# A change to a kernel

A Trainium2 kernel in Tile for eight cores. Each change is traced through the code before it is run; then its result is given, and at the end why.

## The inputs

From the reference program:

~~~python
D_MODEL = 1024
BATCH = 1
SEQ = 1024
DEPTH = 1
GRID_W = 64
HG_HEADS = 4
HG_DK = 128
HG_DV = 128
HG_W = HG_HEADS * HG_DK
HG_CHUNK = 64
AT_HEADS = 8
AT_KV_HEADS = 2
AT_GROUP = AT_HEADS // AT_KV_HEADS
AT_HD = 64
AT_W = AT_HEADS * AT_HD
AT_KV_W = AT_KV_HEADS * AT_HD
Q_BLOCK = 128
ROPE_THETA = 10000.0
ROPE_AXIS_DIM = AT_HD // 2
D_FF = 2816
CONV_W = 3
EPS = 1e-6
IN_SIZES = (HG_W, HG_W, HG_W, HG_W, HG_W,
            AT_W, AT_KV_W, AT_KV_W,
            D_MODEL, D_MODEL)
D_IN = int(sum(IN_SIZES))
IN_SPLITS = tuple(int(v) for v in np.cumsum(IN_SIZES)[:-1])
kernel_name = "hybrid_hgrn2_gqa2drope_convffn_encoder"
_first_inputs = setup_float32
_narrow_inputs = setup_float32
~~~

The reference program's inputs, by name, type and shape, before any split over the cores:

~~~text
x: bfloat16 [1, 1024, 1024]
norm1_g: bfloat16 [1, 1024]
w_in: bfloat16 [1, 1024, 5376]
hg_lb_fwd: bfloat16 [2, 512]
hg_lb_bwd: bfloat16 [2, 512]
hg_onorm_g: bfloat16 [1, 128]
q_norm_g: bfloat16 [1, 64]
k_norm_g: bfloat16 [1, 64]
w_branch_a: bfloat16 [1, 512, 1024]
w_branch_b: bfloat16 [1, 512, 1024]
w_out: bfloat16 [1, 1024, 1024]
norm2_g: bfloat16 [1, 1024]
w_up: bfloat16 [1, 1024, 5632]
conv_w: bfloat16 [1, 3, 5632]
conv_b: bfloat16 [1, 5632]
w_down: bfloat16 [1, 2816, 1024]
~~~

## The kernel

This version passes the check below.

~~~python
from contextlib import ExitStack
import ml_dtypes
import numpy as np
import concourse.bass as bass
from concourse import mybir
BF = mybir.dt.bfloat16
FH = mybir.dt.float16
F32 = mybir.dt.float32
U8 = mybir.dt.uint8
AF = mybir.ActivationFunctionType
OP = mybir.AluOpType
AX = mybir.AxisListType
EPS = 1e-6
GROUPS = [list(range(8))]
def input_shard_spec():
    return {}
def _tables():
    bf = ml_dtypes.bfloat16
    eye = np.eye(128, dtype=np.float32)
    perm = np.stack([eye, eye[::-1]]).astype(bf)
    pos = np.arange(1024)
    inv = 10000.0 ** (-np.arange(0, 32, 2, dtype=np.float32) / 32.0)
    trig = []
    for d in range(2):
        t = pos if d == 0 else 1023 - pos
        cols = []
        for p in (t // 64, t % 64):
            ang = p.astype(np.float32)[:, None] * inv[None, :]
            cols.append((np.cos(ang), np.sin(ang)))
        cos = np.concatenate([cols[0][0], cols[0][0], cols[1][0], cols[1][0]], axis=1)
        sin = np.concatenate([-cols[0][1], cols[0][1], -cols[1][1], cols[1][1]], axis=1)
        cs = np.stack([cos, sin], axis=1)
        trig.append(cs.reshape(8, 128, 128).transpose(1, 0, 2).reshape(128, 1024))
    trig = np.stack(trig).astype(np.float16)
    hm = np.ones((8, 130), np.float32)
    hm[0, 0] = 0
    hm[7, 129] = 0
    core = np.concatenate([hm, (np.arange(8) % 2)[:, None].astype(np.float32)], axis=1).astype(bf)
    p = np.arange(128)
    amask = ((p[:, None] <= p[None, :]) & (p[:, None] // 64 == p[None, :] // 64)).astype(np.uint8)
    return perm, trig, core, amask
def kernel(tc, ins, outs):
    nc = tc.nc
    out = outs[0]
    pid = nc.partition_id()
    dirv = pid % 2
    head = pid // 2
    kvh = pid // 4
    perm_np, trig_np, core_np, amask_np = _tables()
    perm_d = nc.inline_tensor(perm_np, "c_perm")
    trig_d = nc.inline_tensor(trig_np, "c_trig")
    core_d = nc.inline_tensor(core_np, "c_core")
    amask_d = nc.inline_tensor(amask_np, "c_amask")
    x = ins["x"][0]
    w_in = ins["w_in"][0]
    w_up = ins["w_up"][0]
    w_down = ins["w_down"][0]
    V, S, G, T, Y = nc.vector, nc.scalar, nc.gpsimd, nc.tensor, nc.sync
    with ExitStack() as es:
        P = es.enter_context(tc.sbuf_pool(name="P", bufs=1))
        W = es.enter_context(tc.sbuf_pool(name="W", bufs=10))
        esP = ExitStack()
        PS = esP.enter_context(tc.psum_pool(name="PS", bufs=1))
        NB = {"s1": 2, "s2": 2, "pv": 1, "b1": 2, "gx": 1}
        def bank(shape, name="pb", tag="b1"):
            return PS.tile(shape, F32, name=name, tag=tag, bufs=NB[tag])
        esA = ExitStack()
        A = esA.enter_context(tc.sbuf_pool(name="A", bufs=1))
        esX = ExitStack()
        X = esX.enter_context(tc.sbuf_pool(name="X", bufs=1))
        perm = P.tile([128, 128], BF, name="perm")
        ident = P.tile([128, 128], BF, name="ident")
        S.dma_start(out=perm[:], in_=perm_d[bass.ds(dirv, 1), :, :].rearrange("a p f -> p (a f)"))
        S.dma_start(out=ident[:], in_=perm_d[0])
        nident = P.tile([128, 128], BF, name="nident")
        xt = [X.tile([128, 1024], BF, name="xt%d" % i) for i in range(8)]
        win = X.tile([128, 8, 576], BF, name="win")
        def xload(i):
            Y.dma_start(out=xt[i][:], in_=x[bass.ds((dirv * (7 - 2 * i) + i) * 128, 128), :])
        def wcols(dst0, off, n):
            Y.dma_start(out=win[:, :, dst0:dst0 + n],
                        in_=w_in[:, bass.ds(off, n)].rearrange("(k p) c -> p k c", p=128))
        for i in range(4):
            xload(i)
        wcols(256, 2560 + pid * 64, 64)
        wcols(320, 3072 + kvh * 64, 64)
        wcols(384, 512 + head * 128, 128)
        wcols(512, 3200 + kvh * 64, 64)
        for i in range(4, 8):
            xload(i)
        wcols(0, 1024 + dirv * 512 + head * 128, 128)
        xo = X.tile([128, 1024], BF, name="xo")
        xh = X.tile([2, 1024], BF, name="xh")
        Y.dma_start(out=xo[:], in_=x[bass.ds(pid * 128, 128), :])
        Y.dma_start(out=xh[0:1, :], in_=x[bass.ds((pid * 128 + 1023) % 1024, 1), :])
        Y.dma_start(out=xh[1:2, :], in_=x[bass.ds((pid * 128 + 128) % 1024, 1), :])
        wcols(128, head * 128, 128)
        vrow = P.tile([128, 3, 128], BF, name="vrow")
        V.memset(vrow[0:32, 0, :], 0.0)
        epsc = P.tile([128, 1], F32, name="epsc")
        V.memset(epsc[:], EPS)
        S.dma_start(out=vrow[0:8, 0, :], in_=ins["norm1_g"][0].rearrange("(r f) -> r f", f=128))
        S.preload_act_table_set("natural_log_exp_and_others")
        G.dma_start(out=vrow[16:18, 0, :], in_=ins["hg_lb_fwd"][:, bass.ds(head * 128, 128)])
        G.dma_start(out=vrow[18:20, 0, :], in_=ins["hg_lb_bwd"][:, bass.ds(head * 128, 128)])
        G.dma_start(out=vrow[20:21, 0, :], in_=ins["hg_onorm_g"][:, :])
        G.dma_start(out=vrow[8:16, 0, :], in_=ins["norm2_g"][0].rearrange("(r f) -> r f", f=128))
        gqk = P.tile([128, 2, 64], BF, name="gqk")
        G.dma_start(out=gqk[:, 0, :], in_=ins["q_norm_g"][0:1, :].to_broadcast([128, 64]))
        G.dma_start(out=gqk[:, 1, :], in_=ins["k_norm_g"][0:1, :].to_broadcast([128, 64]))
        trig = A.tile([128, 8, 2, 64], FH, name="trig")
        G.dma_start(out=trig[:], in_=trig_d[bass.ds(dirv, 1), :, :].rearrange("a p (t c d) -> p (a t) c d", t=8, c=2))
        corec = P.tile([128, 131], BF, name="corec")
        G.dma_start(out=corec[:], in_=core_d[bass.ds(pid, 1), :].to_broadcast([128, 131]))
        amask = P.tile([128, 128], U8, name="amask")
        G.dma_start(out=amask[:], in_=amask_d[:, :])
        G.dma_start(out=vrow[0:44, 1, :], in_=ins["conv_w"][0, 0].rearrange("(r f) -> r f", f=128))
        G.dma_start(out=vrow[44:88, 1, :], in_=ins["conv_w"][0, 1].rearrange("(r f) -> r f", f=128))
        G.dma_start(out=vrow[0:44, 2, :], in_=ins["conv_w"][0, 2].rearrange("(r f) -> r f", f=128))
        G.dma_start(out=vrow[44:88, 2, :], in_=ins["conv_b"][0].rearrange("(r f) -> r f", f=128))
        def wtile():
            return W.tile([128, 4096], BF, name="wt", tag="wt")
        gp = []
        for i in range(5):
            t = wtile()
            tv = t[:].rearrange("p (k c) -> p k c", k=8)
            c0 = (2048, 4352, 4864, 3328, 3840)[i]
            Y.dma_start(out=tv, in_=w_in[:, c0:c0 + 512].rearrange("(k p) c -> p k c", p=128))
            gp.append(tv)
        wa = wtile()[:].rearrange("p (k c) -> p k c", k=4)
        Y.dma_start(out=wa, in_=ins["w_branch_a"][0].rearrange("(k p) c -> p k c", p=128))
        wb = wtile()[:].rearrange("p (k c) -> p k c", k=4)
        Y.dma_start(out=wb, in_=ins["w_branch_b"][0].rearrange("(k p) c -> p k c", p=128))
        wo = []
        for o in range(2):
            t = wtile()[:].rearrange("p (k c) -> p k c", k=4)
            Y.dma_start(out=t, in_=ins["w_out"][0][o * 512:(o + 1) * 512, :].rearrange("(k p) c -> p k c", p=128))
            wo.append(t)
        wu, wd = [None] * 11, [None] * 6
        def load_up(i, t):
            t = t.rearrange("p (k g c) -> p k g c", k=8, g=2)
            for g in range(2):
                c0 = g * 2816 + i * 256
                Y.dma_start(out=t[:, :, g, :], in_=w_up[:, c0:c0 + 256].rearrange("(k p) c -> p k c", p=128))
            wu[i] = t
        def load_down(i, t):
            n = 4 if i < 5 else 2
            t = t.rearrange("p (k c) -> p k c", k=4)
            Y.dma_start(out=t[:, 0:n], in_=w_down[i * 512:i * 512 + n * 128, :].rearrange("(k p) c -> p k c", p=128))
            wd[i] = t
        ffn_order = []
        for i in range(6):
            ffn_order += [(load_up, 2 * i)] + ([(load_up, 2 * i + 1)] if i < 5 else []) + [(load_down, i)]
        onesm = P.tile([128, 128], BF, name="onesm")
        G.memset(onesm[:], 1.0 / 1024)
        onesh = P.tile([128, 128], BF, name="onesh")
        G.memset(onesh[:], 1.0 / 128)
        rmask = A.tile([128, 1024], BF, name="rmask")
        G.memset(rmask[:], 1.0)
        G.memset(rmask[:].rearrange("p (n c) -> p n c", c=64)[:, :, 0:1], 0.0)
        def rsqrt(dst, src, scale=1.0):
            S.activation(dst, src, AF.Ln, scale=scale, bias=epsc[:])
            S.activation(dst, dst, AF.Exp, scale=-0.5)
        uT = P.tile([128, 8, 1024], FH, name="uT", tag="uT")
        stat = A.tile([128, 16], F32, name="stat")
        permr = A.tile([128, 8, 128], FH, name="permr")
        vec = P.tile([128, 24], F32, name="vec")
        g1c, g2c, onc = vec[:, 0:8], vec[:, 8:16], vec[:, 20:21]
        corf = P.tile([128, 131], F32, name="corf")
        hmask, dflag = corf[:, 0:130], corf[:, 130:131]
        lbd = P.tile([128, 8], F32, name="lbd")
        lb, omlb, nomlb = lbd[:, 4:5], lbd[:, 5:6], lbd[:, 6:7]
        sg = A.tile([128, 1024], F32, name="sg", tag="sg")
        qh = A.tile([128, 1024], BF, name="qh")
        tok = A.tile([128, 8, 384], FH, name="tok")
        G.memset(tok[:, :, 320:384], 1.0)
        def sq_act(i):
            jk = A.tile([128, 1024], BF, name="jka", tag="ep")
            S.activation(jk[:], xt[i][:], AF.Square, accum_out=stat[:, i:i + 1])
        def sq_dve(i):
            jk = A.tile([128, 1024], BF, name="jkv", tag="en")
            V.scalar_tensor_tensor(out=jk[:], in0=xt[i][:], scalar=1.0, in1=xt[i][:],
                                   op0=OP.mult, op1=OP.mult, accum_out=stat[:, i:i + 1])
        def rs(i, n):
            rsqrt(stat[:, 8 + i:8 + i + n], stat[:, i:i + n], 1.0 / 1024)
            for ii in range(i, i + n):
                V.tensor_scalar(out=permr[:, ii, :], in0=perm[:], scalar1=stat[:, 8 + ii:9 + ii], scalar2=None, op0=OP.mult)
        def tr(hf):
            for k in range(8):
                pt = bank([128, 512], "tps", "s1" if k % 2 else "s2")
                for q in range(4):
                    T.matmul(pt[:, q * 128:(q + 1) * 128], lhsT=xt[hf * 4 + q][:, k * 128:(k + 1) * 128],
                             rhs=permr[:, hf * 4 + q, :], start=True, stop=True)
                dst = uT[:, k, hf * 512:(hf + 1) * 512]
                if k % 2 == 0:
                    S.activation(dst, pt[:], AF.Copy, scale=g1c[:, k:k + 1])
                else:
                    V.tensor_scalar(out=dst, in0=pt[:], scalar1=g1c[:, k:k + 1], scalar2=None, op0=OP.mult)
        def tokproj(i):
            pp = bank([128, 320], "pp")
            for k in range(8):
                T.matmul(pp[:], lhsT=uT[:, k, i * 128:(i + 1) * 128], rhs=win[:, k, 256:576], start=(k == 0), stop=(k == 7))
            S.activation(tok[:, i, 0:320], pp[:], AF.Copy)
        def proj(hf, w0, tag):
            pf = bank([128, 512], "pf", tag)
            for k in range(8):
                T.matmul(pf[:], lhsT=win[:, k, w0:w0 + 128], rhs=uT[:, k, hf * 512:(hf + 1) * 512],
                         start=(k == 0), stop=(k == 7))
            return pf
        def sigmoid_exp(dst, src, tmp, scale=-1.0):
            S.activation(tmp, src, AF.Exp, scale=scale)
            S.activation(tmp, tmp, AF.Ln, bias=1.0)
            S.activation(dst, tmp, AF.Exp, scale=-1.0)
        gl = A.tile([128, 1024], F32, name="gl", tag="gl")
        xT = P.tile([128, 8, 130], BF, name="xT")
        uO = P.tile([128, 8, 130], FH, name="uO")
        sqo = X.tile([128, 8, 130], BF, name="sqo")
        ro = X.tile([128, 130], FH, name="ro")
        rof = X.tile([128, 130], F32, name="rof")
        cvec = P.tile([128, 176], F32, name="cvec")
        cwc = [cvec[:, 0:44], cvec[:, 44:88], cvec[:, 88:132]]
        cbc = cvec[:, 132:176]
        def own_tr(q):
            pt = bank([128, 4, 128], "xtp", "s2" if q else "s1")
            for j in range(4):
                k = q * 4 + j
                T.matmul(pt[:, j, :], lhsT=xo[:, k * 128:(k + 1) * 128], rhs=ident[:], start=True, stop=True)
            V.tensor_copy(out=xT[:, q * 4:q * 4 + 4, 1:129], in_=pt[:])
        def own_halo():
            pt = bank([128, 8, 2], "xhp", "gx")
            for k in range(8):
                T.matmul(pt[:, k, :], lhsT=xh[0:2, k * 128:(k + 1) * 128], rhs=ident[0:2, 0:2], start=True, stop=True)
            V.tensor_copy(out=xT[:, :, 0:130:129], in_=pt[:])
        cg = A.tile([128, 8, 2, 64], FH, name="cg")
        sgn = A.tile([128, 8, 2, 64], FH, name="sgn")
        for c in range(2):
            G.tensor_tensor(out=cg[:, :, c, :], in0=trig[:, :, 0, :],
                            in1=gqk[:, c:c + 1, :].to_broadcast([128, 8, 64]), op=OP.mult)
            for ax in range(2):
                for hh in range(2):
                    d0 = ax * 32 + hh * 16
                    s0 = ax * 32 + (1 - hh) * 16
                    G.tensor_tensor(out=sgn[:, :, c, d0:d0 + 16], in0=trig[:, :, 1, d0:d0 + 16],
                                    in1=gqk[:, c:c + 1, s0:s0 + 16].to_broadcast([128, 8, 16]), op=OP.mult)
        G.tensor_scalar(out=nident[:], in0=ident[:], scalar1=-1.0, scalar2=None, op0=OP.mult)
        qT = A.tile([128, 1024], FH, name="qT")
        kT = A.tile([128, 1024], FH, name="kT")
        G.memset(qT[64:128, :], 0.0)
        G.memset(kT[64:128, :], 0.0)
        G.memset(kT[64:65, :], 1.0)
        qk_t = {}
        def qk_sum(hf):
            qk = tok[:, hf * 4:hf * 4 + 4, 0:128]
            qsq = A.tile([128, 4, 128], BF, name="qsq", tag="qsq", bufs=2)
            V.tensor_tensor(out=qsq[:], in0=qk, in1=qk, op=OP.mult)
            qms = A.tile([128, 8], F32, name="qms", tag="qms", bufs=2)
            V.tensor_reduce(out=qms[:], in_=qsq[:].rearrange("p t (c d) -> p (t c) d", d=64), axis=AX.X, op=OP.add)
            qk_t[hf] = qms
        def qk_rms(hf):
            rsqrt(qk_t[hf][:], qk_t[hf][:], 1.0 / 64)
        def qk_rope(hf):
            ts = slice(hf * 4, hf * 4 + 4)
            qk = tok[:, ts, 0:128]
            qm2 = qk_t[hf][:].rearrange("p (t c) -> p t c", c=2)
            qn = A.tile([128, 4, 128], FH, name="qn", tag="qn", bufs=2)
            V.tensor_tensor(out=qn[:].rearrange("p t (c d) -> p t c d", d=64),
                            in0=qk.rearrange("p t (c d) -> p t c d", d=64),
                            in1=qm2.unsqueeze(3).to_broadcast([128, 4, 2, 64]), op=OP.mult)
            r1 = A.tile([128, 4, 128], FH, name="r1", tag="r1", bufs=2)
            V.tensor_tensor(out=r1[:], in0=qn[:], in1=cg[:, ts].rearrange("p t c d -> p t (c d)"), op=OP.mult)
            r2 = A.tile([128, 4, 128], FH, name="r2", tag="qsq", bufs=2)
            qn5 = qn[:].rearrange("p t (x h d) -> p (t x) h d", h=2, d=16)
            r25 = r2[:].rearrange("p t (x h d) -> p (t x) h d", h=2, d=16)
            sg5 = sgn[:, ts].rearrange("p t c (x h d) -> p (t c x) h d", h=2, d=16)
            for hh in range(2):
                V.tensor_tensor(out=r25[:, :, hh, :], in0=qn5[:, :, 1 - hh, :], in1=sg5[:, :, hh, :], op=OP.mult)
            qr = A.tile([128, 4, 128], FH, name="qr", tag="qn", bufs=2)
            V.tensor_tensor(out=qr[:], in0=r1[:], in1=r2[:], op=OP.add)
            qk_t[hf] = qr
        def qk_tr(hf, c):
            pt = bank([64, 512], "qkp", "s1" if c else "s2")
            for j in range(4):
                T.matmul(pt[:, j * 128:(j + 1) * 128], lhsT=qk_t[hf][:, j, c * 64:(c + 1) * 64], rhs=ident[:],
                         start=True, stop=True)
            S.activation((kT if c else qT)[0:64, hf * 512:(hf + 1) * 512], pt[:], AF.Copy,
                         scale=1.0 if c else 0.125)
        kk = A.tile([128, 1024], BF, name="kk")
        bc = A.tile([128, 1024], F32, name="bc")
        b3 = bc[:].rearrange("p (n c) -> p n c", c=64)
        al = A.tile([128, 16], F32, name="al")
        kd = A.tile([128, 1024], BF, name="kd")
        qd = A.tile([128, 1024], BF, name="qd")
        sq_ = A.tile([128, 1024], F32, name="sq_", tag="sg")
        graw = P.tile([128, 20, 130], BF, name="graw")
        gsig = P.tile([128, 20, 130], BF, name="gsig")
        og = P.tile([128, 4, 130], BF, name="og")
        with tc.manual_schedule(engines={mybir.EngineType.Activation, mybir.EngineType.DVE, mybir.EngineType.PE}):
            sq_act(0)
            sq_dve(1)
            sq_act(2)
            vps = bank([128, 32], "vps", "gx")
            T.matmul(vps[:, 0:32], lhsT=vrow[0:32, 0, :], rhs=ident[0:32, 0:32], start=True, stop=True)
            sq_dve(3)
            V.tensor_copy(out=vec[:], in_=vps[:, 0:24])
            rs(0, 4)
            tr(0)
            sq_act(4)
            sq_dve(5)
            tokproj(0)
            tokproj(1)
            sq_act(6)
            sq_dve(7)
            rs(4, 4)
            tokproj(2)
            V.tensor_copy(out=corf[:], in_=corec[:])
            V.tensor_sub(out=lbd[:, 0:1], in0=vec[:, 16:17], in1=vec[:, 17:18])
            V.tensor_sub(out=lbd[:, 1:2], in0=vec[:, 18:19], in1=vec[:, 19:20])
            V.tensor_sub(out=lbd[:, 2:3], in0=lbd[:, 1:2], in1=lbd[:, 0:1])
            V.scalar_tensor_tensor(out=lbd[:, 4:5], in0=lbd[:, 2:3], scalar=dflag, in1=lbd[:, 0:1], op0=OP.mult, op1=OP.add)
            V.tensor_scalar(out=lbd[:, 5:6], in0=lbd[:, 4:5], scalar1=-1.0, scalar2=None, op0=OP.mult)
            sigmoid_exp(lbd[:, 4:6], lbd[:, 4:6], lbd[:, 0:2])
            f0 = proj(0, 0, "pv")
            tr(1)
            tokproj(3)
            V.tensor_scalar(out=lbd[:, 6:7], in0=lbd[:, 5:6], scalar1=-1.0, scalar2=None, op0=OP.mult)
            S.activation(gl[:, 0:512], f0[:], AF.Exp, scale=-1.0)
            f1 = proj(1, 0, "gx")
            qk_sum(0)
            qk_rms(0)
            S.activation(gl[:, 512:1024], f1[:], AF.Exp, scale=-1.0)
            qk_rope(0)
            S.activation(gl[:], gl[:], AF.Ln, bias=1.0)
            tokproj(4)
            S.activation(sg[:], gl[:], AF.Exp, scale=-1.0)
            G.tensor_scalar(out=kk[:], in0=sg[:], scalar1=nomlb, scalar2=omlb, op0=OP.mult, op1=OP.add)
            tokproj(5)
            own_tr(0)
            S.activation(gl[:], sg[:], AF.Ln, scale=omlb, bias=lb)
            own_tr(1)
            tokproj(6)
            own_halo()
            V.tensor_tensor_scan(out=bc[:], data0=rmask[:], data1=gl[:], initial=0.0, op0=OP.mult, op1=OP.add)
            G.tensor_tensor(out=sqo[:], in0=xT[:], in1=xT[:], op=OP.mult)
            G.tensor_tensor(out=uO[:], in0=xT[:], in1=g1c.unsqueeze(2).to_broadcast([128, 8, 130]), op=OP.mult)
            tokproj(7)
            qk_tr(0, 1)
            qk_tr(0, 0)
            q0 = proj(0, 128, "pv")
            qk_sum(1)
            qk_rms(1)
            bm = A.tile([128, 16, 64], F32, name="bm", tag="gl")
            V.tensor_tensor(out=bm[:], in0=b3, in1=b3[:, :, 31:32].to_broadcast([128, 16, 64]), op=OP.subtract)
            qk_rope(1)
            V.tensor_tensor(out=al[:, 0:15].unsqueeze(2), in0=bm[:, 0:15, 63:64], in1=b3[:, 1:16, 31:32], op=OP.add)
            ep = A.tile([128, 1024], BF, name="ep", tag="ep")
            en = A.tile([128, 1024], BF, name="en", tag="en")
            bmf = bm[:].rearrange("p n c -> p (n c)")
            S.activation(en[:], bmf, AF.Exp, scale=-1.0)
            q1 = proj(1, 128, "gx")
            V.tensor_tensor(out=kd[:], in0=kk[:], in1=en[:], op=OP.mult)
            ps = bank([128, 130], "rpso", "b1")
            for k in range(8):
                T.matmul(ps[:], lhsT=onesm[:], rhs=sqo[:, k, :], start=(k == 0), stop=(k == 7))
            S.activation(rof[:], ps[:], AF.Ln, bias=epsc[:])
            S.activation(ro[:], rof[:], AF.Exp, scale=-0.5)
            S.activation(sq_[:, 0:512], q0[:], AF.Exp, scale=-1.0)
            qk_tr(1, 1)
            qk_tr(1, 0)
            V.tensor_tensor(out=uO[:], in0=uO[:], in1=ro[:].unsqueeze(1).to_broadcast([128, 8, 130]), op=OP.mult)
            S.activation(sq_[:, 512:1024], q1[:], AF.Exp, scale=-1.0)
            S.activation(sq_[:], sq_[:], AF.Ln, bias=1.0)
            S.activation(sq_[:], sq_[:], AF.Exp, scale=-1.0)
            S.activation(al[:, 0:15], al[:, 0:15], AF.Exp)
        esX.close()
        PT = esA.enter_context(tc.sbuf_pool(name="PT", bufs=1))
        SIG0 = 12
        def gate_units():
            n = 0
            for i in range(5):
                for c2 in range(2):
                    pg = bank([128, 2, 130], "pg", ("s2", "s2", "gx", "pv", "gx", "gx", "b1", "gx", "b1", "gx")[n])
                    for j in range(2):
                        c = c2 * 2 + j
                        for k in range(8):
                            T.matmul(pg[:, j, :], lhsT=gp[i][:, k, c * 128:(c + 1) * 128], rhs=uO[:, k, :],
                                     start=(k == 0), stop=(k == 7))
                        if j == 0:
                            yield
                    g0 = (0, 12, 16, 4, 8)[i] + c2 * 2
                    if n < SIG0 // 2:
                        S.activation(graw[:, g0:g0 + 2, :], pg[:], AF.Copy)
                    else:
                        S.activation(gsig[:, g0:g0 + 2, :], pg[:], AF.Sigmoid)
                    n += 1
                    yield
        units = gate_units()
        def fill(n=1):
            for _ in range(n):
                next(units, None)
        nmx = PT.tile([128, 2, 8], F32, name="nmx")
        nmb = PT.tile([128, 8], FH, name="nmb")
        aT = PT.tile([64, 1026], BF, name="aT")
        G.memset(aT[:, 0:1026:1025], 0.0)
        rden = PT.tile([64, 1024], F32, name="rden")
        def smax(i, hf):
            ps = bank([128, 512], "smax", "s1")
            T.matmul(ps[:], lhsT=qT[:, i * 128:(i + 1) * 128],
                     rhs=kT[:, hf * 512:(hf + 1) * 512], start=True, stop=True)
            V.tensor_reduce(out=nmx[:, hf, i:i + 1], in_=ps[:], axis=AX.X, op=OP.max)
        def putmax(hq):
            ts = slice(hq * 4, hq * 4 + 4)
            V.tensor_tensor(out=nmb[:, ts], in0=nmx[:, 0, ts], in1=nmx[:, 1, ts], op=OP.max)
            pm = bank([128, 512], "pm", "s2")
            for j in range(4):
                i = hq * 4 + j
                T.matmul(pm[64:65, j * 128:(j + 1) * 128], lhsT=nmb[:, i:i + 1], rhs=nident[:], start=True, stop=True)
            S.activation(qT[64:65, hq * 512:(hq + 1) * 512], pm[64:65, :], AF.Copy)
        def sexp(hq, kt):
            ps = bank([128, 512], "sexp", "s2")
            T.matmul(ps[:], lhsT=kT[:, kt * 128:(kt + 1) * 128], rhs=qT[:, hq * 512:(hq + 1) * 512], start=True, stop=True)
            pe = PT.tile([128, 512], FH, name="pe", tag="pe", bufs=6)
            S.activation(pe[:], ps[:], AF.Exp)
            return pe
        def pvmm(pv, kt, pe):
            T.matmul(pv[:], lhsT=tok[:, kt, 256:384], rhs=pe[:], start=(kt == 0), stop=(kt == 7))
        def attdiv(hq, pv):
            sl = slice(hq * 512, (hq + 1) * 512)
            S.activation(rden[:, sl], pv[64:128, :], AF.Ln)
            e = S.activation(rden[:, sl], rden[:, sl], AF.Exp, scale=-1.0)
            V.tensor_tensor(out=aT[:, 1 + hq * 512:1 + (hq + 1) * 512], in0=pv[0:64, :], in1=rden[:, sl], op=OP.mult)
            return e.ins
        kdT = PT.tile([128, 8, 128], BF, name="kdT")
        asb = PT.tile([128, 8, 128], BF, name="asb")
        tn = PT.tile([128, 16, 128], BF, name="tn")
        oT = PT.tile([128, 1026], BF, name="oT")
        G.memset(asb[:], 0.0)
        G.memset(oT[:, 0:1026:1025], 0.0)
        def kdt(q):
            pt = bank([128, 4, 128], "kdp")
            for j in range(4):
                i = q * 4 + j
                T.matmul(pt[:, j, :], lhsT=kd[:, i * 128:(i + 1) * 128], rhs=ident[:], start=True, stop=True)
            S.activation(kdT[:, q * 4:q * 4 + 4, :], pt[:], AF.Copy)
        def intra(q):
            pa = bank([128, 4, 128], "pa")
            for j in range(4):
                sl = slice((q * 4 + j) * 128, (q * 4 + j + 1) * 128)
                T.matmul(pa[:, j, :], lhsT=kd[:, sl], rhs=qd[:, sl], start=True, stop=True)
            V.copy_predicated(out=asb[:, q * 4:q * 4 + 4, :], mask=amask[:].unsqueeze(1).to_broadcast([128, 4, 128]), data=pa[:])
        pu = {}
        def umm(q):
            for o in range(2):
                pu[q, o] = bank([128, 4, 128], "pu%d" % o)
            for j in range(8):
                n = q * 8 + j
                if n < 15:
                    hp = (n % 2) * 64
                    T.matmul(pu[q, n % 2][:, j // 2, :], lhsT=kdT[hp:hp + 64, n // 2, :], rhs=tok[hp:hp + 64, n // 2, 128:256],
                             start=True, stop=True)
        wsts = []
        def state(n):
            wst = PT.tile([128, 128], F32, name="wst", tag="wst", bufs=5)
            src = pu[n // 8, n % 2][:, (n % 8) // 2, :]
            if n == 0:
                V.tensor_copy(out=wst[:], in_=src)
            else:
                V.scalar_tensor_tensor(out=wst[:], in0=wsts[-1][:], scalar=al[:, n - 1:n], in1=src,
                                       op0=OP.mult, op1=OP.add)
            if n % 2:
                G.tensor_scalar(out=tn[:, n + 1, :], in0=wst[:], scalar1=al[:, n:n + 1], scalar2=None, op0=OP.mult)
            else:
                S.activation(tn[:, n + 1, :], wst[:], AF.Copy, scale=al[:, n:n + 1])
            wsts.append(wst)
        def omm(hf):
            po = bank([128, 512], "po")
            for j in range(4):
                i = hf * 4 + j
                T.matmul(po[:, j * 128:(j + 1) * 128], lhsT=tok[:, i, 128:256], rhs=asb[:, i, :],
                         start=(j == 0), stop=False, skip_group_check=True)
            for j in range(8):
                n = hf * 8 + j
                if n:
                    T.matmul(po[:, j * 64:(j + 1) * 64], lhsT=tn[:, n, :], rhs=qd[:, n * 64:(n + 1) * 64],
                             start=False, stop=(j == 7), skip_group_check=True)
            if hf:
                V.tensor_copy(out=oT[:, 1 + hf * 512:1 + (hf + 1) * 512], in_=po[:])
            else:
                S.activation(oT[:, 1 + hf * 512:1 + (hf + 1) * 512], po[:], AF.Copy)
        snd = P.tile([128, 8, 130], BF, name="snd")
        recv = P.tile([128, 8, 130], BF, name="recv")
        sndb = P.tile([64, 8, 130], BF, name="sndb")
        recvb = P.tile([64, 8, 130], BF, name="recvb")
        def put(sn, src, i, eng):
            slot = dirv * (7 - 2 * i) + i
            eng.tensor_copy(out=sn[:, bass.ds(slot, 1), :], in_=src[:, i * 128:i * 128 + 130].unsqueeze(1))
        with tc.manual_schedule(engines={mybir.EngineType.PE, mybir.EngineType.DVE}):
            kdt(0)
            kdt(1)
            S.activation(ep[:], bmf, AF.Exp)
            fill(2)
            for i in range(4):
                smax(i, 0)
                smax(i, 1)
                if i < 2:
                    V.tensor_tensor(out=qh[:, i * 512:(i + 1) * 512], in0=(q0, q1)[i][:], in1=sq_[:, i * 512:(i + 1) * 512], op=OP.mult)
                if i == 1:
                    G.tensor_tensor(out=qd[:], in0=qh[:], in1=ep[:], op=OP.mult)
                fill(1)
            putmax(0)
            smax(4, 0)
            smax(4, 1)
            fill(2)
            pv = bank([128, 512], "pv0", "pv")
            pes = []
            for kt in range(8):
                pes.append(sexp(0, kt))
                if kt < 6:
                    smax(5 + kt // 2, kt % 2)
                if kt == 5:
                    putmax(1)
                if kt:
                    pvmm(pv, kt - 1, pes[kt - 1])
                if kt == 1:
                    umm(0)
                if 2 <= kt < 6:
                    state(kt - 2)
            state(4)
            state(5)
            pvmm(pv, 7, pes[7])
            attdiv(0, pv)
            state(6)
            state(7)
            vps = bank([128, 176], "vps2", "gx")
            T.matmul(vps[:, 0:88], lhsT=vrow[0:88, 1, :], rhs=ident[0:88, 0:88], start=True, stop=True)
            T.matmul(vps[:, 88:176], lhsT=vrow[0:88, 2, :], rhs=ident[0:88, 0:88], start=True, stop=True)
            S.activation(cvec[:], vps[:], AF.Copy)
            pv = bank([128, 512], "pv1", "pv")
            pes = []
            for kt in range(8):
                pes.append(sexp(1, kt))
                if kt == 1:
                    umm(1)
                    for n in range(8, 15):
                        state(n)
                if kt:
                    pvmm(pv, kt - 1, pes[kt - 1])
                if kt == 2:
                    intra(0)
                if kt == 4:
                    intra(1)
                if kt == 6:
                    omm(0)
                if kt in (3, 5):
                    fill(2)
            pvmm(pv, 7, pes[7])
            omm(1)
            for i in range(3):
                put(sndb, aT, i, V)
            for i in range(4, 8):
                put(snd, oT, i, V)
            last_exp = attdiv(1, pv)
            for i in range(3, 8):
                put(sndb, aT, i, V)
            with tc.issue_after(last_exp), tc.manual_schedule(engines={mybir.EngineType.Activation}):
                S.activation(gsig[:, 0:4, :], graw[:, 0:4, :], AF.Sigmoid)
                S.activation(gsig[:, 12:20, :], graw[:, 12:20, :], AF.Sigmoid)
                fill(8)
                S.preload_act_table_set("natural_log_exp_and_others")
        for i in range(4):
            put(snd, oT, i, G)
        with tc.collective(replica_groups=GROUPS, shared_outs=[recv[:], recvb[:]], sems=2) as cc:
            incs = [cc.remote_dma_broadcast_einops(rc[:], sn[:], remote_sem=sem, rearrange="R p S f -> S p R f")
                    for sn, rc, sem in ((snd, recv, cc.sems[0]), (sndb, recvb, cc.sems[1]))]
            for rc, sem, inc in zip((recv, recvb), cc.sems, incs):
                cc.wait_inc(sem, inc, acquire=[rc[:]])
        esA.close()
        esP.close()
        PS = es.enter_context(tc.psum_pool(name="PB", bufs=1))
        NB = {"b1": 5, "gx": 1, "pd": 2}
        ut2 = P.tile([128, 2, 4096], BF, name="ut2", tag="uT")
        W2 = es.enter_context(tc.sbuf_pool(name="W2", bufs=5))
        gate_dma = P.tile([64, 8], BF, name="gate_dma")
        with tc.manual_schedule(engines={mybir.EngineType.SP}):
            for i, (ld, a) in enumerate(ffn_order):
                if i == 7:
                    Y.dma_start(out=gate_dma[:], in_=recvb[:, :, 0])
                if i < 2:
                    ld(a, ut2[:, i, :])
                elif 8 <= i < 13:
                    ld(a, W2.tile([128, 4096], BF, name="wt2", tag="wt2")[:])
                else:
                    ld(a, wtile()[:])
        B = es.enter_context(tc.sbuf_pool(name="B", bufs=1))
        with tc.manual_schedule(engines={mybir.EngineType.Activation, mybir.EngineType.DVE, mybir.EngineType.PE}):
            V.scalar_tensor_tensor(out=og[:], in0=graw[:, 0:4, :], scalar=onc, in1=gsig[:, 0:4, :], op0=OP.mult, op1=OP.mult)
            oh = B.tile([128, 4, 130], BF, name="oh")
            rv = recv[:].rearrange("p (h d) f -> p h d f", d=2)
            V.tensor_tensor(out=oh[:], in0=rv[:, :, 0, 0:130], in1=rv[:, :, 1, 129::-1], op=OP.add)
            sga, sgb = gsig[:, 4:12, :], gsig[:, 12:20, :]
            ohg = B.tile([128, 4, 130], BF, name="ohg")
            V.tensor_tensor(out=ohg[:], in0=oh[:], in1=og[:], op=OP.mult)
            rb = B.tile([128, 4, 130], BF, name="rb")
            rbv = recvb[:].rearrange("p (h d) f -> p h d f", d=2)
            V.tensor_copy(out=rb[0:64, :, :], in_=rbv[:, :, 0, :])
            V.tensor_copy(out=rb[64:128, :, :], in_=rbv[:, :, 1, 129::-1])
            osq = B.tile([128, 4, 130], BF, name="osq")
            S.activation(osq[:], oh[:], AF.Square)
            ors = B.tile([128, 4, 130], F32, name="ors")
            oa = B.tile([128, 4, 130], BF, name="oa")
            for q in range(2):
                ps = bank([128, 2, 130], "ops")
                T.matmul(ps[:], lhsT=onesh[:], rhs=osq[:, q * 2:q * 2 + 2, :], start=True, stop=True)
                rsqrt(ors[:, q * 2:q * 2 + 2, :], ps[:])
            mT = B.tile([128, 8, 130], BF, name="mT")
            tbs = []
            for c2 in range(4):
                pb_ = bank([128, 2, 130], "yb")
                for j in range(2):
                    c = c2 * 2 + j
                    for k in range(4):
                        T.matmul(pb_[:, j, :], lhsT=wb[:, k, c * 128:(c + 1) * 128], rhs=rb[:, k, :],
                                 start=(k == 0), stop=(k == 3))
                tb = B.tile([128, 2, 130], F32, name="tb", tag="tb", bufs=4)
                V.tensor_tensor(out=tb[:], in0=pb_[:], in1=sgb[:, c2 * 2:c2 * 2 + 2, :], op=OP.mult)
                tbs.append(tb)
            V.tensor_tensor(out=oa[:], in0=ohg[:], in1=ors[:], op=OP.mult)
            for c2 in range(4):
                pa_ = bank([128, 2, 130], "ya")
                for j in range(2):
                    c = c2 * 2 + j
                    for k in range(4):
                        T.matmul(pa_[:, j, :], lhsT=wa[:, k, c * 128:(c + 1) * 128], rhs=oa[:, k, :],
                                 start=(k == 0), stop=(k == 3))
                ta = B.tile([128, 2, 130], F32, name="ta", tag="ta", bufs=2)
                V.tensor_tensor(out=ta[:], in0=pa_[:], in1=sga[:, c2 * 2:c2 * 2 + 2, :], op=OP.mult)
                V.tensor_tensor(out=mT[:, c2 * 2:c2 * 2 + 2, :], in0=ta[:], in1=tbs[c2][:], op=OP.add)
            x2 = B.tile([128, 8, 130], F32, name="x2")
            x2b = B.tile([128, 8, 128], BF, name="x2b")
            hn = B.tile([128, 8, 130], FH, name="hn")
            sq2 = B.tile([128, 8, 130], BF, name="sq2")
            rp = bank([128, 130], "rp", "gx")
            for c2 in range(4):
                ps = bank([128, 2, 130], "wo")
                for j in range(2):
                    c = c2 * 2 + j
                    for k in range(8):
                        T.matmul(ps[:, j, :], lhsT=wo[k // 4][:, k % 4, c * 128:(c + 1) * 128], rhs=mT[:, k, :],
                                 start=(k == 0), stop=(k == 7))
                cs = slice(c2 * 2, c2 * 2 + 2)
                V.tensor_tensor(out=x2[:, cs, :], in0=ps[:], in1=xT[:, cs, :], op=OP.add)
                S.activation(sq2[:, cs, :], x2[:, cs, :], AF.Square)
                G.tensor_tensor(out=hn[:, cs, :], in0=x2[:, cs, :], in1=g2c[:, cs].unsqueeze(2).to_broadcast([128, 2, 130]), op=OP.mult)
                G.tensor_copy(out=x2b[:, cs, :], in_=x2[:, cs, 1:129])
            for k in range(8):
                T.matmul(rp[:], lhsT=onesm[:], rhs=sq2[:, k, :], start=(k == 0), stop=(k == 7))
            rf = B.tile([128, 130], F32, name="rf")
            rsqrt(rf[:], rp[:])
            rh = B.tile([128, 130], FH, name="rh")
            V.tensor_tensor(out=rh[:], in0=rf[:], in1=hmask, op=OP.mult)
            for q in range(2):
                V.tensor_tensor(out=hn[:, q * 4:q * 4 + 4, :], in0=hn[:, q * 4:q * 4 + 4, :],
                                in1=rh[:].unsqueeze(1).to_broadcast([128, 4, 130]), op=OP.mult)
            S.preload_act_table_set("silu_and_others")
        hh_ = B.tile([128, 22, 128], BF, name="hh")
        pd = [bank([128, 512], "pd%d" % hf, "pd") for hf in range(2)]
        COLS = ((0, 512), (512, 256), (768, 256))
        def down(j, piece):
            c0, n = COLS[piece]
            T.matmul(pd[c0 // 512][:, c0 % 512:c0 % 512 + n], lhsT=hh_[:, j, :], rhs=wd[j // 4][:, j % 4, c0:c0 + n],
                     start=False, stop=(j == 21), skip_group_check=True)
        cv, ups = {}, {}
        def up(j):
            ps = bank([128, 2, 130], "up")
            for g in (1, 0):
                for k in range(8):
                    T.matmul(ps[:, g, :], lhsT=wu[j // 2][:, k, g, (j % 2) * 128:(j % 2) * 128 + 128], rhs=hn[:, k, :],
                             start=(k == 0), stop=(k == 7))
            ups[j] = ps
        def conv(j):
            ps = ups.pop(j)
            a, b = {}, {}
            for g in (1, 0):
                ct = g * 22 + j
                a[g] = B.tile([128, 128], F32, name="c0", tag="c0", bufs=4)
                S.activation(a[g][:], ps[:, g, 0:128], AF.Identity, scale=cwc[0][:, ct:ct + 1], bias=cbc[:, ct:ct + 1])
            for t in (1, 2):
                for g in (1, 0):
                    ct = g * 22 + j
                    b[g] = B.tile([128, 128], F32, name="c%d" % t, tag="c%d" % t, bufs=4)
                    V.scalar_tensor_tensor(out=b[g][:], in0=ps[:, g, t:t + 128], scalar=cwc[t][:, ct:ct + 1], in1=a[g][:],
                                           op0=OP.mult, op1=OP.add)
                    a[g] = b[g]
            cv[j] = a
        def gate(j):
            c = cv.pop(j)
            sl_ = B.tile([128, 128], F32, name="sl_", tag="sl_", bufs=3)
            S.activation(sl_[:], c[1][:], AF.Silu)
            G.tensor_tensor(out=hh_[:, j, :], in0=c[0][:], in1=sl_[:], op=OP.mult)
        osb = B.tile([128, 1024], BF, name="osb")
        everyt = P.tile([128, 8192], BF, name="every", tag="uT")
        outv = out[0].rearrange("(r p) f -> p r f", p=128)
        with tc.manual_schedule(engines={mybir.EngineType.PE, mybir.EngineType.DVE, mybir.EngineType.Activation}):
            for j in range(22):
                up(j)
                conv(j)
                if j == 1:
                    for hf in range(2):
                        for c in range(4):
                            T.matmul(pd[hf][:, c * 128:(c + 1) * 128], lhsT=x2b[:, hf * 4 + c, :], rhs=ident[:],
                                     start=(c == 0), stop=False, skip_group_check=True)
                if j >= 1:
                    gate(j - 1)
                if j >= 3:
                    down(j - 3, 0)
            gate(21)
            down(19, 0)
            for j in range(12):
                down(j, 1)
            for j in (20, 21):
                down(j, 0)
            S.activation(osb[:, 0:512], pd[0][:], AF.Copy)
            for j in range(12, 22):
                down(j, 1)
            V.tensor_copy(out=osb[:, 512:768], in_=pd[1][:, 0:256])
            for j in range(22):
                down(j, 2)
            S.activation(osb[:, 768:1024], pd[1][:, 256:512], AF.Copy)
        ehs = [everyt[:, c0 * 8:(c0 + n) * 8].rearrange("p (r f) -> p r f", r=8) for c0, n in COLS]
        with tc.collective(replica_groups=GROUPS, shared_outs=ehs, sems=3) as cc:
            incs = [cc.remote_dma_broadcast_einops(eh, osb[:, c0:c0 + n], remote_sem=sem, repeat="R p f -> S p R f")
                    for (c0, n), eh, sem in zip(COLS, ehs, cc.sems)]
            for eh, sem, inc in zip(ehs, cc.sems, incs):
                cc.wait_inc(sem, inc, acquire=[eh])
        for (c0, n), eh in zip(COLS, ehs):
            Y.dma_start(out=outv[:, :, c0:c0 + n], in_=eh)
~~~

## The check

Each version is built for the chip and then run in the instruction-level simulator with its race detector on. The run must end, and the outputs must be finite and agree with the reference within bounds. A version can fail by a data race, a semaphore race, a deadlock, NaN or inf, wrong values, a read of memory that it has not written, or a refusal by the build. The simulator fills memory that was never written with NaN and refuses most reads of bytes that still belong to an earlier tile. Tile gives a tile its slot at its first write; tiles of one tag take their slots in the order in which the code first writes them, while other ready work may be reordered; a deadlock over slots is found when the kernel is built. The race detector takes semaphore waits and drains, with what follows from them, as order. Queue order serves between TensorE's matmuls and transposes, except in the row-tile case below; on another engine it does not order a compute instruction's write after an earlier compute instruction's read, whatever the distance. It also counts as data races, when nothing orders them, two engines on one PSUM bank and 32-partition quadrant, reads included; two matmuls from different row tiles of one tiling mode into one bank and quadrant; and two Pool instructions in which different Q7 cores both read or both write the same 16 partitions, the cores being counted from each operand's start partition. A wait on an engine's compute instruction covers its earlier compute instructions. Most reads of SBUF or PSUM bytes last written under another tensor's name are refused, padding included.

## Change 1, to the kernel above

~~~diff
--- before.py
+++ after.py
@@ -278,7 +278,7 @@
             V.tensor_tensor(out=qr[:], in0=r1[:], in1=r2[:], op=OP.add)
             qk_t[hf] = qr
         def qk_tr(hf, c):
-            pt = bank([64, 512], "qkp", "s1" if c else "s2")
+            pt = bank([64, 512], "qkp", "s2" if hf or not c else "s1")
             for j in range(4):
                 T.matmul(pt[:, j * 128:(j + 1) * 128], lhsT=qk_t[hf][:, j, c * 64:(c + 1) * 64], rhs=ident[:],
                          start=True, stop=True)
@@ -294,6 +294,13 @@
         graw = P.tile([128, 20, 130], BF, name="graw")
         gsig = P.tile([128, 20, 130], BF, name="gsig")
         og = P.tile([128, 4, 130], BF, name="og")
+        nmx = A.tile([128, 2, 8], F32, name="nmx")
+        kd2 = A.tile([128, 1024], BF, name="kd2")
+        def smax(i, hf):
+            ps = bank([128, 512], "smax", "s1")
+            T.matmul(ps[:], lhsT=qT[:, i * 128:(i + 1) * 128],
+                     rhs=kT[:, hf * 512:(hf + 1) * 512], start=True, stop=True)
+            V.tensor_reduce(out=nmx[:, hf, i:i + 1], in_=ps[:], axis=AX.X, op=OP.max)
         with tc.manual_schedule(engines={mybir.EngineType.Activation, mybir.EngineType.DVE, mybir.EngineType.PE}):
             sq_act(0)
             sq_dve(1)
@@ -339,6 +346,10 @@
             own_tr(1)
             tokproj(6)
             own_halo()
+            vps = bank([128, 176], "vps2", "gx")
+            T.matmul(vps[:, 0:88], lhsT=vrow[0:88, 1, :], rhs=ident[0:88, 0:88], start=True, stop=True)
+            T.matmul(vps[:, 88:176], lhsT=vrow[0:88, 2, :], rhs=ident[0:88, 0:88], start=True, stop=True)
+            S.activation(cvec[:], vps[:], AF.Copy)
             V.tensor_tensor_scan(out=bc[:], data0=rmask[:], data1=gl[:], initial=0.0, op0=OP.mult, op1=OP.add)
             G.tensor_tensor(out=sqo[:], in0=xT[:], in1=xT[:], op=OP.mult)
             G.tensor_tensor(out=uO[:], in0=xT[:], in1=g1c.unsqueeze(2).to_broadcast([128, 8, 130]), op=OP.mult)
@@ -346,6 +357,8 @@
             qk_tr(0, 1)
             qk_tr(0, 0)
             q0 = proj(0, 128, "pv")
+            smax(0, 0)
+            smax(1, 0)
             qk_sum(1)
             qk_rms(1)
             bm = A.tile([128, 16, 64], F32, name="bm", tag="gl")
@@ -358,27 +371,31 @@
             S.activation(en[:], bmf, AF.Exp, scale=-1.0)
             q1 = proj(1, 128, "gx")
             V.tensor_tensor(out=kd[:], in0=kk[:], in1=en[:], op=OP.mult)
+            S.activation(al[:, 0:15], al[:, 0:15], AF.Exp)
+            G.tensor_tensor(out=kd2[:, 0:960].rearrange("p (n c) -> p n c", c=64), in0=kd[:, 0:960].rearrange("p (n c) -> p n c", c=64),
+                            in1=al[:, 0:15].unsqueeze(2).to_broadcast([128, 15, 64]), op=OP.mult)
             ps = bank([128, 130], "rpso", "b1")
             for k in range(8):
                 T.matmul(ps[:], lhsT=onesm[:], rhs=sqo[:, k, :], start=(k == 0), stop=(k == 7))
             S.activation(rof[:], ps[:], AF.Ln, bias=epsc[:])
             S.activation(ro[:], rof[:], AF.Exp, scale=-0.5)
-            S.activation(sq_[:, 0:512], q0[:], AF.Exp, scale=-1.0)
+            smax(2, 0)
+            smax(3, 0)
             qk_tr(1, 1)
             qk_tr(1, 0)
             V.tensor_tensor(out=uO[:], in0=uO[:], in1=ro[:].unsqueeze(1).to_broadcast([128, 8, 130]), op=OP.mult)
+            S.activation(sq_[:, 0:512], q0[:], AF.Exp, scale=-1.0)
             S.activation(sq_[:, 512:1024], q1[:], AF.Exp, scale=-1.0)
             S.activation(sq_[:], sq_[:], AF.Ln, bias=1.0)
             S.activation(sq_[:], sq_[:], AF.Exp, scale=-1.0)
-            S.activation(al[:, 0:15], al[:, 0:15], AF.Exp)
         esX.close()
         PT = esA.enter_context(tc.sbuf_pool(name="PT", bufs=1))
-        SIG0 = 12
+        SIG0 = 8
         def gate_units():
             n = 0
             for i in range(5):
                 for c2 in range(2):
-                    pg = bank([128, 2, 130], "pg", ("s2", "s2", "gx", "pv", "gx", "gx", "b1", "gx", "b1", "gx")[n])
+                    pg = bank([128, 2, 130], "pg", ("s2", "s2", "gx", "pv", "gx", "s2", "s2", "b1", "s2", "b1")[n])
                     for j in range(2):
                         c = c2 * 2 + j
                         for k in range(8):
@@ -397,19 +414,14 @@
         def fill(n=1):
             for _ in range(n):
                 next(units, None)
-        nmx = PT.tile([128, 2, 8], F32, name="nmx")
         nmb = PT.tile([128, 8], FH, name="nmb")
         aT = PT.tile([64, 1026], BF, name="aT")
         G.memset(aT[:, 0:1026:1025], 0.0)
         rden = PT.tile([64, 1024], F32, name="rden")
-        def smax(i, hf):
-            ps = bank([128, 512], "smax", "s1")
-            T.matmul(ps[:], lhsT=qT[:, i * 128:(i + 1) * 128],
-                     rhs=kT[:, hf * 512:(hf + 1) * 512], start=True, stop=True)
-            V.tensor_reduce(out=nmx[:, hf, i:i + 1], in_=ps[:], axis=AX.X, op=OP.max)
-        def putmax(hq):
+        def maxrow(hq):
             ts = slice(hq * 4, hq * 4 + 4)
             V.tensor_tensor(out=nmb[:, ts], in0=nmx[:, 0, ts], in1=nmx[:, 1, ts], op=OP.max)
+        def putmax(hq):
             pm = bank([128, 512], "pm", "s2")
             for j in range(4):
                 i = hq * 4 + j
@@ -437,42 +449,41 @@
         G.memset(oT[:, 0:1026:1025], 0.0)
         def kdt(q):
             pt = bank([128, 4, 128], "kdp")
-            for j in range(4):
+            n = 3 if q else 4
+            for j in range(n):
                 i = q * 4 + j
-                T.matmul(pt[:, j, :], lhsT=kd[:, i * 128:(i + 1) * 128], rhs=ident[:], start=True, stop=True)
-            S.activation(kdT[:, q * 4:q * 4 + 4, :], pt[:], AF.Copy)
+                T.matmul(pt[:, j, :], lhsT=kd2[:, i * 128:(i + 1) * 128], rhs=ident[:], start=True, stop=True)
+            if q:
+                T.matmul(pt[0:64, 3, :], lhsT=kd2[:, 896:960], rhs=ident[:], start=True, stop=True)
+                S.activation(kdT[0:64, 7, :], pt[0:64, 3, :], AF.Copy)
+            S.activation(kdT[:, q * 4:q * 4 + n, :], pt[:, 0:n, :], AF.Copy)
         def intra(q):
-            pa = bank([128, 4, 128], "pa")
+            pa = bank([128, 4, 128], "pa", "b1" if q else "pv")
+            pas.append(pa)
             for j in range(4):
                 sl = slice((q * 4 + j) * 128, (q * 4 + j + 1) * 128)
                 T.matmul(pa[:, j, :], lhsT=kd[:, sl], rhs=qd[:, sl], start=True, stop=True)
-            V.copy_predicated(out=asb[:, q * 4:q * 4 + 4, :], mask=amask[:].unsqueeze(1).to_broadcast([128, 4, 128]), data=pa[:])
-        pu = {}
+        def amsk(q):
+            V.copy_predicated(out=asb[:, q * 4:q * 4 + 4, :], mask=amask[:].unsqueeze(1).to_broadcast([128, 4, 128]), data=pas[q][:])
+        pu, pas = {}, []
         def umm(q):
             for o in range(2):
-                pu[q, o] = bank([128, 4, 128], "pu%d" % o)
+                pu[q, o] = bank([128, 4, 128], "pu%d" % o, "s1" if q else "b1")
             for j in range(8):
                 n = q * 8 + j
                 if n < 15:
                     hp = (n % 2) * 64
                     T.matmul(pu[q, n % 2][:, j // 2, :], lhsT=kdT[hp:hp + 64, n // 2, :], rhs=tok[hp:hp + 64, n // 2, 128:256],
                              start=True, stop=True)
-        wsts = []
         def state(n):
-            wst = PT.tile([128, 128], F32, name="wst", tag="wst", bufs=5)
             src = pu[n // 8, n % 2][:, (n % 8) // 2, :]
             if n == 0:
-                V.tensor_copy(out=wst[:], in_=src)
+                V.tensor_copy(out=tn[:, 1, :], in_=src)
             else:
-                V.scalar_tensor_tensor(out=wst[:], in0=wsts[-1][:], scalar=al[:, n - 1:n], in1=src,
+                V.scalar_tensor_tensor(out=tn[:, n + 1, :], in0=tn[:, n, :], scalar=al[:, n:n + 1], in1=src,
                                        op0=OP.mult, op1=OP.add)
-            if n % 2:
-                G.tensor_scalar(out=tn[:, n + 1, :], in0=wst[:], scalar1=al[:, n:n + 1], scalar2=None, op0=OP.mult)
-            else:
-                S.activation(tn[:, n + 1, :], wst[:], AF.Copy, scale=al[:, n:n + 1])
-            wsts.append(wst)
         def omm(hf):
-            po = bank([128, 512], "po")
+            po = bank([128, 512], "po", "s1" if hf else "b1")
             for j in range(4):
                 i = hf * 4 + j
                 T.matmul(po[:, j * 128:(j + 1) * 128], lhsT=tok[:, i, 128:256], rhs=asb[:, i, :],
@@ -494,66 +505,70 @@
             slot = dirv * (7 - 2 * i) + i
             eng.tensor_copy(out=sn[:, bass.ds(slot, 1), :], in_=src[:, i * 128:i * 128 + 130].unsqueeze(1))
         with tc.manual_schedule(engines={mybir.EngineType.PE, mybir.EngineType.DVE}):
+            def qmul(i):
+                V.tensor_tensor(out=qh[:, i * 512:(i + 1) * 512], in0=(q0, q1)[i][:], in1=sq_[:, i * 512:(i + 1) * 512], op=OP.mult)
+            S.activation(ep[:], bmf, AF.Exp)
+            smax(0, 1)
+            smax(1, 1)
+            fill(1)
+            smax(2, 1)
+            fill(1)
+            smax(3, 1)
+            maxrow(0)
             kdt(0)
+            fill(1)
+            smax(4, 0)
+            putmax(0)
+            smax(4, 1)
+            qmul(0)
+            fill(1)
             kdt(1)
-            S.activation(ep[:], bmf, AF.Exp)
-            fill(2)
-            for i in range(4):
-                smax(i, 0)
-                smax(i, 1)
-                if i < 2:
-                    V.tensor_tensor(out=qh[:, i * 512:(i + 1) * 512], in0=(q0, q1)[i][:], in1=sq_[:, i * 512:(i + 1) * 512], op=OP.mult)
-                if i == 1:
-                    G.tensor_tensor(out=qd[:], in0=qh[:], in1=ep[:], op=OP.mult)
-                fill(1)
-            putmax(0)
-            smax(4, 0)
-            smax(4, 1)
-            fill(2)
             pv = bank([128, 512], "pv0", "pv")
             pes = []
             for kt in range(8):
                 pes.append(sexp(0, kt))
                 if kt < 6:
                     smax(5 + kt // 2, kt % 2)
-                if kt == 5:
-                    putmax(1)
+                if kt == 2:
+                    qmul(1)
+                    G.tensor_tensor(out=qd[:], in0=qh[:], in1=ep[:], op=OP.mult)
                 if kt:
                     pvmm(pv, kt - 1, pes[kt - 1])
-                if kt == 1:
+                if kt == 6:
                     umm(0)
-                if 2 <= kt < 6:
-                    state(kt - 2)
-            state(4)
-            state(5)
+                    maxrow(1)
+                    putmax(1)
+                    state(0)
+                    state(1)
+            umm(1)
             pvmm(pv, 7, pes[7])
+            state(2)
+            state(3)
+            fill(2)
             attdiv(0, pv)
-            state(6)
-            state(7)
-            vps = bank([128, 176], "vps2", "gx")
-            T.matmul(vps[:, 0:88], lhsT=vrow[0:88, 1, :], rhs=ident[0:88, 0:88], start=True, stop=True)
-            T.matmul(vps[:, 88:176], lhsT=vrow[0:88, 2, :], rhs=ident[0:88, 0:88], start=True, stop=True)
-            S.activation(cvec[:], vps[:], AF.Copy)
-            pv = bank([128, 512], "pv1", "pv")
+            for n in range(4, 8):
+                state(n)
+            pv = bank([128, 512], "pv1", "gx")
             pes = []
             for kt in range(8):
                 pes.append(sexp(1, kt))
-                if kt == 1:
-                    umm(1)
-                    for n in range(8, 15):
-                        state(n)
                 if kt:
                     pvmm(pv, kt - 1, pes[kt - 1])
                 if kt == 2:
                     intra(0)
-                if kt == 4:
                     intra(1)
-                if kt == 6:
+                    amsk(0)
+                    for n in range(8, 11):
+                        state(n)
+                    amsk(1)
+                    for n in range(11, 15):
+                        state(n)
+                if kt == 5:
                     omm(0)
-                if kt in (3, 5):
-                    fill(2)
+                if kt >= 6:
+                    fill(1)
+            omm(1)
             pvmm(pv, 7, pes[7])
-            omm(1)
             for i in range(3):
                 put(sndb, aT, i, V)
             for i in range(4, 8):
@@ -563,8 +578,8 @@
                 put(sndb, aT, i, V)
             with tc.issue_after(last_exp), tc.manual_schedule(engines={mybir.EngineType.Activation}):
                 S.activation(gsig[:, 0:4, :], graw[:, 0:4, :], AF.Sigmoid)
-                S.activation(gsig[:, 12:20, :], graw[:, 12:20, :], AF.Sigmoid)
-                fill(8)
+                S.activation(gsig[:, 12:16, :], graw[:, 12:16, :], AF.Sigmoid)
+                fill(20)
                 S.preload_act_table_set("natural_log_exp_and_others")
         for i in range(4):
             put(snd, oT, i, G)
~~~

### Trace

1. Hunks in order.
 - `qk_tr`: for hf=1 both transposes use tag `s2`.
 - `nmx` (64 B) and new `kd2` (2048 B) go into pool `A`; `smax` moves up.
 - `vps2`/`cvec` moves to after `own_halo`, tag `gx`.
 - `smax(0..3, 0)` enters the first block; `al` Exp moves up; Pool writes `kd2`; the Exp of `sq_[:, 0:512]` moves down.
 - `SIG0` 12→8, gate tags changed; `putmax` split into `maxrow` and `putmax`.
 - `kdt` reads `kd2` and skips chunk 15; `intra` is split from `amsk`; `umm`, `omm`, `pa` and `pv1` get new tags; `state` drops `wst`.
 - The second block is reordered; the final sigmoids become 0:4 and 12:16, then `fill(20)`.

2. Algebra of `state`. Before: wst_n = al_{n-1}·wst_{n-1} + U_n and tn[n+1] = al_n·wst_n. Hence tn[n+1] = al_n·tn[n] + al_n·U_n. The new code takes al_n·U_n from `kd2 = kd*al`, and `scalar=al[:, n:n + 1]` multiplies `tn[:, n, :]`. n=0: tn[1] = al_0·U_0. n=7: tn[8] from tn[7]. n=14: tn[15], with al[:,14:15] inside the 15 exponentiated columns. `al` and `kd` share the key partition, so the scaling is on the right axis. The carried state is now bf16, so rounding repeats over 15 decaying steps; `tn` was already bf16 at the matmul. A modest loss.

3. Is `al` exponentiated before its readers? DVE writes al[:,0:15] after `bm`, the Exp follows in code, and the Pool multiply comes after it. Tile records these as dependencies across engines. The Pool operands are all SBUF, 15×64 columns, full partitions: legal.

4. `kdt(1)`: n=3 covers columns 512:896; the extra matmul has K=128, M=64, reads kd2[:,896:960] and writes pt[0:64,3,:]. Two ScalarE copies read only written PSUM. kdT[64:128,7] stays unwritten: who reads it? `umm` requires `n < 15`; n=14 has hp=0 and reads rows 0:64. n=15 would be the only reader, so no NaN enters.

5. Moved `smax(i,0)`, i=0..3: lhsT qT columns 0:512, kT columns 0:512, both from `qk_tr(0, ·)`, earlier in code. Rows 64:128 of qT are zero and kT row 64 is one, by memset. putmax(0) writes qT row 64 only after smax(3,1). smax(5..7) end at kt=5; putmax(1) comes at kt=6, with `maxrow(1)` before it. Every half of `nmx` is written.

6. Slots in the first block. `gx`: vps, f1, own_halo, vps2, q1, each evacuated by a ScalarE or DVE instruction earlier in code than the next allocation. `s2`: after tr and own_tr(1), qk_tr(0,0), then qk_tr(1,1) and qk_tr(1,0). `s1`: smax alternates behind DVE reduces. DVE order is smax reduces, then qk_sum(1); PE needs nothing later from DVE for those. No cycle.

7. Slots in the second block.
 - `s2` (2): unit 0, unit 1, pm, then sexp. Unit 1's first half is issued before putmax(0) and its second half after. pm takes unit 0's slot, freed by a ScalarE copy; unit 1's second half precedes sexp(0,0) on PE.
 - `pv` (1): q0 until qmul(0), pv0 until attdiv(0), pa0 until amsk(0), unit 3 at kt=6 and 7.
 - `gx` (1): q1 until qmul(1) at kt=2, unit 2 by `fill(2)`, pv1, unit 4 after attdiv(1).

8. `b1` (2): kdt(0), kdt(1), pu[0,0], pu[0,1], pa1, omm(0), units 7 and 9. pa1 waits for the last read of pu[0,0], state(6); omm(0) for state(7). DVE order: state(0..3), the attdiv multiply, state(4..7), amsk(0), state(8..10), amsk(1), state(11..14). None of states 4..7 needs PE work behind intra(1). `s1`: pu[1,0] and pu[1,1] after smax(7,1); omm(1) waits for states 13 and 14, which DVE issues at kt=2. Does amsk(1) stall state(11)? intra(1) needs `qd`, from qmul(1) at the earlier kt=2 and Pool. It closes.

9. Bank conflicts: even and odd chunks use separate banks pu[q,0] and pu[q,1], so row tiles 0 and 64 do not share a bank. Unit 3's matmuls interleave with pvmm in other banks. In `omm`, `start=(j == 0)` clears the bank's bits once, so later writes overwrite and then add, as the Trainium skill states in PSUM — Partial Sum Buffer. Re-tagging leaves that unaltered.

10. Gates: n=0..3 copy to graw 0:4 and 12:16; n=4..9 go to gsig 16:20, 4:12. The two sigmoids cover 0:4 and 12:16, so all 20 are filled. Fill calls before the tail: 4+2+2 = 8, four units. The remaining 12 are covered by 20, and `next(units, None)` tolerates the surplus. `og` reads graw 0:4, written.

11. Space while X is open, 32 B rounding.
 - P: five 256 B matrices 1280, vrow 768, gqk 256, amask 128, epsc 32, corec 288, uT 16384, vec 96, corf 544, lbd 32, xT and uO 4160, cvec 704, graw and gsig 10432, og 1056, send/receive 8320, gate_dma 32 = 44512.
 - W: 81920.
 - A before: sixteen 2048 B slots or pairs 32768, sg/gl/bc 12288, tok 6144, stat/qms/al 192 = 51392; now +2112 = 53504.
 - X: 16384+9216+2048+2048+2080+288+544 = 32608.
 - Sum 212544. SBUF — State Buffer gives about 208 KiB usable on trn2. It fits with about 300 B left. PT, at about 22.5 KB, is smaller than X. Tight, since small hidden constants cannot be counted.

12. Operands: `scalar_tensor_tensor` has one PSUM input (pu) and one SBUF input, bf16 output to SBUF: legal. The `amsk` copy_predicated is the old instruction, moved. `pas` is assigned before `intra` is called.

13. Weighing: no certain fault. The riskiest new access is the bf16 recurrence on `tn` together with half-written kdT chunk 7, closed by step 2's identity and by `if n < 15`. Residual risks are the margin of about 300 B and a slot cycle in the reordered block, for which no chain was found. The forecast is a pass.

Verdict before the run: it passes the check (chance of passing: 82 in 100).

### Result

The version passed the check.

## Why change 1 passed

A near version deadlocked:

~~~text
concourse.bass_interp.DeadlockException: Deadlock detected!
Tile pa_843 (needed by I-844, InstMatmult from kernel.py::465) is waiting for a slot of tag 'pv' of pool 'PS' (bufs=1); all of that tag's slots are held by pg_812.
Tile wt_1105 (needed by I-1106, InstDMACopy from kernel.py::144) is waiting for a slot of tag 'wt' (without tag= or offset=, a tile's tag is its name) of pool 'W' (bufs=10); all of that tag's slots are held by wt_1100, wt_1102, wt_174, wt_176, wt_178, wt_180, wt_182, wt_184, wt_186, wt_188.
If the tiles on a line above must be live at the same time, raise bufs= for their tag or give some of them another tag.
[cut]
~~~

From that version to this one:

~~~diff
--- before.py
+++ after.py
@@ -391,10 +391,10 @@
         esX.close()
         PT = esA.enter_context(tc.sbuf_pool(name="PT", bufs=1))
-        SIG0 = 10
+        SIG0 = 8
         def gate_units():
             n = 0
             for i in range(5):
                 for c2 in range(2):
-                    pg = bank([128, 2, 130], "pg", ("s2", "s2", "pv", "gx", "gx", "s2", "s2", "b1", "s2", "b1")[n])
+                    pg = bank([128, 2, 130], "pg", ("s2", "s2", "gx", "pv", "gx", "s2", "s2", "b1", "s2", "b1")[n])
                     for j in range(2):
                         c = c2 * 2 + j
@@ -545,5 +545,5 @@
             state(2)
             state(3)
-            fill(1)
+            fill(2)
             attdiv(0, pv)
             for n in range(4, 8):
@@ -566,4 +566,6 @@
                 if kt == 5:
                     omm(0)
+                if kt >= 6:
+                    fill(1)
             omm(1)
             pvmm(pv, 7, pes[7])
@@ -577,5 +579,5 @@
             with tc.issue_after(last_exp), tc.manual_schedule(engines={mybir.EngineType.Activation}):
                 S.activation(gsig[:, 0:4, :], graw[:, 0:4, :], AF.Sigmoid)
-                S.activation(gsig[:, 12:20, :], graw[:, 12:20, :], AF.Sigmoid)
+                S.activation(gsig[:, 12:16, :], graw[:, 12:16, :], AF.Sigmoid)
                 fill(20)
                 S.preload_act_table_set("natural_log_exp_and_others")
~~~

The easiest place to break was the order of TensorE work around one-slot PSUM tags. The second block lists PE in `manual_schedule`, so its matmuls keep code order, and a slot is free only after its tile's last access. A gate unit spans two `next` calls: the first opens `pg` and yields after `j == 0`, the second finishes and evacuates it.

Both versions make four calls before the first attention loop, which finishes units 0 and 1. The near version then had `fill(1)`: unit 2 took tag `pv` and stopped half-way. Its next call stood in `fill(20)`, behind `intra(0)` on PE, and `intra(0)` needs `pv` (bufs=1). The message says exactly this: `pa_843` waits for `pv`, held by `pg_812`. The `wt_1105` line is likely a consequence.

Here `fill(2)` finishes unit 2 before `pv1` takes `gx`, and unit 2's tag is `gx`, so `pv` goes from `pv0` to `pa`. Unit 3 takes `pv` after `amsk(0)` and gets both calls from `if kt >= 6:`. The tag swap alone would leave a half unit holding `gx` ahead of `pv1` (not run). The rule follows from the code and the message.

On a chip. No chip run of this version is shown, and a pass in the simulator leaves that open.

The trace in hindsight. The forecast was right. Step 7 decided it, with its slot sequences for `pv` ("pa0 until amsk(0), unit 3 at kt=6 and 7") and `gx` ("unit 2 by `fill(2)`, pv1"). Step 10's count supports it: 4+2+2 = 8 calls, four whole units, 12 left for `fill(20)`. Step 7 did not spell out that an odd number of calls would strand a half-written unit, which is what the near version's run shows. The space total recounts to 212544, about 300 B below the roughly 208 KiB usable. One statement in step 6 is too wide: "DVE order is smax reduces, then qk_sum(1)" holds for `smax(0, 0)` and `smax(1, 0)` only, since `smax(2, 0)` and `smax(3, 0)` are issued after `qk_sum(1)`, `qk_rope(1)` and the `kd` multiply. Its conclusion stands, because their `s1` slots come free with earlier instructions and nothing ahead of them on DVE needs later PE work. The pass settles the doubts left in step 13: the tight SBUF margin, a slot cycle in the reordered block, and the rounding of the bf16 recurrence within this check's bounds.

To carry over. When a generator that opens a PSUM tile and yields half-way is interleaved with fixed-order TensorE work, count the calls: check that each open tile gets its finishing call before the next user of its one-slot tag.
